# Ordering of the vector and scalar engines' PSUM reads in the RMS-normalised residual steps after the "out" and "down" products

A Trainium2 kernel in raw Bass, reviewed for correctness before it was run.

## The reference

~~~python
import jax, jax.numpy as jnp
from jax import lax
import numpy as np
import math
D_MODEL = 2048
BATCH = 1
SEQ = 256
DEPTH = 1
CHUNK = 64
QUERY_BLOCK = 128
SB_HEADS = 8
SB_HEAD_DIM = 128
MLA_HEADS = 8
MLA_NOPE_DIM = 128
MLA_ROPE_DIM = 64
MLA_V_DIM = 128
MLA_Q_RANK = 768
MLA_KV_RANK = 512
N_BRANCHES = 2
D_FF = -(-8 * D_MODEL // (3 * 256)) * 256
ROPE_THETA = 10000.0
NORM_EPS = 1e-6
NEG_INF = -1e30
SB_WIDTH = SB_HEADS * SB_HEAD_DIM
MLA_QK_DIM = MLA_NOPE_DIM + MLA_ROPE_DIM
IN_WIDTHS = [SB_WIDTH, SB_WIDTH, SB_WIDTH, MLA_Q_RANK, MLA_KV_RANK, MLA_ROPE_DIM, N_BRANCHES * D_MODEL]
D_IN = int(sum(IN_WIDTHS))
IN_OFFSETS = [int(o) for o in np.cumsum(IN_WIDTHS)[:-1]]
def rms_norm(x, g):
    xf = x.astype(jnp.float32)
    y = xf * lax.rsqrt(jnp.mean(xf * xf, axis=-1, keepdims=True) + NORM_EPS)
    return (y * g.astype(jnp.float32)).astype(x.dtype)
def rope(x, positions):
    half = MLA_ROPE_DIM // 2
    inv_freq = ROPE_THETA ** (-jnp.arange(half, dtype=jnp.float32) / half)
    ang = positions.astype(jnp.float32)[..., None] * inv_freq
    if x.ndim == 4:
        ang = ang[:, :, None, :]
    cos, sin = jnp.cos(ang), jnp.sin(ang)
    xf = x.astype(jnp.float32)
    x1, x2 = xf[..., :half], xf[..., half:]
    return jnp.concatenate([x1 * cos - x2 * sin, x2 * cos + x1 * sin], axis=-1).astype(x.dtype)
def to_blocks(t):
    b, s = t.shape[:2]
    return jnp.moveaxis(t.reshape(b, s // QUERY_BLOCK, QUERY_BLOCK, *t.shape[2:]), 1, 0)
def from_blocks(t):
    t = jnp.moveaxis(t, 0, 1)
    return t.reshape(t.shape[0], -1, *t.shape[3:])
def stick_breaking_attention(q, k, v):
    seq = k.shape[1]
    scale = SB_HEAD_DIM ** -0.5
    key_pos = jnp.arange(seq)
    def one_block(args):
        qb, blk = args
        z = jnp.einsum('bqhd,bkhd->bhqk', qb, k).astype(jnp.float32) * scale
        q_pos = blk * QUERY_BLOCK + jnp.arange(QUERY_BLOCK)
        valid = key_pos[None, :] < q_pos[:, None]
        log_keep = jnp.where(valid, jax.nn.log_sigmoid(-z), 0.0)
        log_suffix = lax.cumsum(log_keep, axis=3, reverse=True) - log_keep
        w = jnp.where(valid, jnp.exp(jax.nn.log_sigmoid(z) + log_suffix), 0.0)
        return jnp.einsum('bhqk,bkhd->bqhd', w.astype(v.dtype), v)
    n_blocks = q.shape[1] // QUERY_BLOCK
    return from_blocks(lax.map(one_block, (to_blocks(q), jnp.arange(n_blocks))))
def mla_attention(q_nope, q_rope, k_nope, k_rope, v):
    seq = k_nope.shape[1]
    scale = MLA_QK_DIM ** -0.5
    key_chunk = jnp.arange(seq) // CHUNK
    def one_block(args):
        qn, qr, blk = args
        s = (jnp.einsum('bqhd,bkhd->bhqk', qn, k_nope)
             + jnp.einsum('bqhr,bkr->bhqk', qr, k_rope)).astype(jnp.float32) * scale
        q_chunk = (blk * QUERY_BLOCK + jnp.arange(QUERY_BLOCK)) // CHUNK
        allowed = key_chunk[None, :] <= q_chunk[:, None]
        p = jax.nn.softmax(jnp.where(allowed, s, NEG_INF), axis=-1)
        return jnp.einsum('bhqk,bkhd->bqhd', p.astype(v.dtype), v)
    n_blocks = q_nope.shape[1] // QUERY_BLOCK
    out = lax.map(one_block, (to_blocks(q_nope), to_blocks(q_rope), jnp.arange(n_blocks)))
    return from_blocks(out)
def first_inputs(seed: int = 0) -> dict:
    key = jax.random.key(seed)
    ks = jax.random.split(key, 20)
    f32 = jnp.float32
    def w(k, shape, fan_in):
        return jax.random.normal(k, shape, f32) * fan_in ** -0.5
    def gain(k, dim):
        return 1.0 + 0.1 * jax.random.normal(k, (DEPTH, dim), f32)
    x = jax.random.normal(ks[0], (BATCH, SEQ, D_MODEL), f32)
    offsets = jax.random.randint(ks[1], (BATCH, 1), 0, 4096) * CHUNK
    positions = (offsets + jnp.arange(SEQ, dtype=jnp.int32)[None, :]).astype(jnp.int32)
    return {
        "x": x,
        "positions": positions,
        "norm_pre_mix": gain(ks[2], D_MODEL),
        "w_in": w(ks[3], (DEPTH, D_MODEL, D_IN), D_MODEL),
        "b_gate": 0.1 * jax.random.normal(ks[4], (DEPTH, N_BRANCHES * D_MODEL), f32),
        "q_norm": gain(ks[5], MLA_Q_RANK),
        "w_uq": w(ks[6], (DEPTH, MLA_Q_RANK, MLA_HEADS * MLA_QK_DIM), MLA_Q_RANK),
        "kv_norm": gain(ks[7], MLA_KV_RANK),
        "w_ukv": w(ks[8], (DEPTH, MLA_KV_RANK, MLA_HEADS * (MLA_NOPE_DIM + MLA_V_DIM)), MLA_KV_RANK),
        "w_o_sb": w(ks[9], (DEPTH, SB_WIDTH, D_MODEL), SB_WIDTH),
        "w_o_mla": w(ks[10], (DEPTH, MLA_HEADS * MLA_V_DIM, D_MODEL), MLA_HEADS * MLA_V_DIM),
        "w_out": w(ks[11], (DEPTH, D_MODEL, D_MODEL), D_MODEL),
        "norm_post_mix": gain(ks[12], D_MODEL),
        "norm_pre_ffn": gain(ks[13], D_MODEL),
        "w_gate_up": w(ks[14], (DEPTH, D_MODEL, 2 * D_FF), D_MODEL),
        "w_down": w(ks[15], (DEPTH, D_FF, D_MODEL), D_FF),
        "norm_post_ffn": gain(ks[16], D_MODEL),
    }
def first_block(x, positions, norm_pre_mix, w_in, b_gate, q_norm, w_uq, kv_norm, w_ukv,
              w_o_sb, w_o_mla, w_out, norm_post_mix, norm_pre_ffn, w_gate_up, w_down,
              norm_post_ffn):
    b, s, _ = x.shape
    h = x
    for l in range(DEPTH):
        u = rms_norm(h, norm_pre_mix[l])
        proj = u @ w_in[l]
        q_sb, k_sb, v_sb, q_lat, kv_lat, k_r, gate_logits = jnp.split(proj, IN_OFFSETS, axis=-1)
        q_sb = q_sb.reshape(b, s, SB_HEADS, SB_HEAD_DIM)
        k_sb = k_sb.reshape(b, s, SB_HEADS, SB_HEAD_DIM)
        v_sb = v_sb.reshape(b, s, SB_HEADS, SB_HEAD_DIM)
        y_sb = stick_breaking_attention(q_sb, k_sb, v_sb).reshape(b, s, SB_WIDTH) @ w_o_sb[l]
        q = (rms_norm(q_lat, q_norm[l]) @ w_uq[l]).reshape(b, s, MLA_HEADS, MLA_QK_DIM)
        q_nope, q_rope = q[..., :MLA_NOPE_DIM], rope(q[..., MLA_NOPE_DIM:], positions)
        kv = (rms_norm(kv_lat, kv_norm[l]) @ w_ukv[l]).reshape(b, s, MLA_HEADS, MLA_NOPE_DIM + MLA_V_DIM)
        k_nope, v_mla = kv[..., :MLA_NOPE_DIM], kv[..., MLA_NOPE_DIM:]
        k_rope = rope(k_r, positions)
        y_mla = mla_attention(q_nope, q_rope, k_nope, k_rope, v_mla).reshape(b, s, MLA_HEADS * MLA_V_DIM) @ w_o_mla[l]
        gates = jax.nn.sigmoid((gate_logits + b_gate[l]).astype(jnp.float32)).astype(h.dtype)
        g_sb, g_mla = gates[..., :D_MODEL], gates[..., D_MODEL:]
        mixed = (g_sb * y_sb + g_mla * y_mla) @ w_out[l]
        h = h + rms_norm(mixed, norm_post_mix[l])
        gu = rms_norm(h, norm_pre_ffn[l]) @ w_gate_up[l]
        g, up = gu[..., :D_FF], gu[..., D_FF:]
        h = h + rms_norm((jax.nn.silu(g) * up) @ w_down[l], norm_post_ffn[l])
    return h
DEPTH_2 = 2
GRID_W = 64
N_MIXERS = 2
BLOCK_Q = 128
CHUNK_2 = 128
RMS_EPS = 1e-6
LN_EPS = 1e-5
A_HEADS = 16
A_KV_HEADS = 4
A_HEAD_DIM = D_MODEL // A_HEADS
A_GROUP = A_HEADS // A_KV_HEADS
A_WIDTH = A_HEADS * A_HEAD_DIM
A_KV_WIDTH = A_KV_HEADS * A_HEAD_DIM
A_IN = 2 * A_WIDTH + 2 * A_KV_WIDTH
R_HEADS = 8
R_QK_DIM = D_MODEL // R_HEADS
R_V_DIM = 2 * R_QK_DIM
R_QK_WIDTH = R_HEADS * R_QK_DIM
R_V_WIDTH = R_HEADS * R_V_DIM
R_IN = 2 * R_QK_WIDTH + 2 * R_V_WIDTH
R_DECAY_BASE = 5.0
N_A_LAYERS = (DEPTH_2 + 1) // N_MIXERS
N_R_LAYERS = DEPTH_2 // N_MIXERS
ALPHA = (2.0 * DEPTH_2) ** 0.25
BETA = (8.0 * DEPTH_2) ** -0.25
def axial_rope_tables(seq_len, head_dim):
    rows_n = seq_len // GRID_W
    row = jnp.repeat(jnp.arange(rows_n, dtype=jnp.float32), GRID_W)
    col = jnp.tile(jnp.arange(GRID_W, dtype=jnp.float32), rows_n)
    half = head_dim // 2
    inv_freq = ROPE_THETA ** (-jnp.arange(0, half, 2, dtype=jnp.float32) / half)
    ang_r = row[:, None] * inv_freq
    ang_c = col[:, None] * inv_freq
    ang = jnp.concatenate([ang_r, ang_r, ang_c, ang_c], axis=-1)
    return jnp.cos(ang), jnp.sin(ang)
def apply_rope(x, cos, sin):
    x32 = x.astype(jnp.float32)
    a, b, c, d = jnp.split(x32, 4, axis=-1)
    rot = jnp.concatenate([-b, a, -d, c], axis=-1)
    out = x32 * cos[None, :, None, :] + rot * sin[None, :, None, :]
    return out.astype(x.dtype)
def rms_norm_2(x, gain):
    x32 = x.astype(jnp.float32)
    y = x32 * lax.rsqrt(jnp.mean(x32 * x32, axis=-1, keepdims=True) + RMS_EPS)
    return (y * gain.astype(jnp.float32)).astype(x.dtype)
def layer_norm(x, gain, bias):
    x32 = x.astype(jnp.float32)
    mu = jnp.mean(x32, axis=-1, keepdims=True)
    var = jnp.mean(jnp.square(x32 - mu), axis=-1, keepdims=True)
    y = (x32 - mu) * lax.rsqrt(var + LN_EPS)
    return (y * gain.astype(jnp.float32) + bias.astype(jnp.float32)).astype(x.dtype)
def head_group_norm(x):
    x32 = x.astype(jnp.float32)
    mu = jnp.mean(x32, axis=-1, keepdims=True)
    var = jnp.mean(jnp.square(x32 - mu), axis=-1, keepdims=True)
    return ((x32 - mu) * lax.rsqrt(var + LN_EPS)).astype(x.dtype)
def attention_mixer(h, w_in, q_gain, k_gain, w_out, cos, sin):
    B, S, _ = h.shape
    proj = h @ w_in
    q, k, v, g = jnp.split(proj, [A_WIDTH, A_WIDTH + A_KV_WIDTH, A_WIDTH + 2 * A_KV_WIDTH], axis=-1)
    q = q.reshape(B, S, A_HEADS, A_HEAD_DIM)
    k = k.reshape(B, S, A_KV_HEADS, A_HEAD_DIM)
    v = v.reshape(B, S, A_KV_HEADS, A_HEAD_DIM)
    q = apply_rope(rms_norm_2(q, q_gain), cos, sin) * (A_HEAD_DIM ** -0.5)
    k = apply_rope(rms_norm_2(k, k_gain), cos, sin)
    n_blocks = S // BLOCK_Q
    qb_all = q.reshape(B, n_blocks, BLOCK_Q, A_KV_HEADS, A_GROUP, A_HEAD_DIM).transpose(1, 0, 3, 4, 2, 5)
    def block(qb):
        s = jnp.einsum('bkgqd,bskd->bkgqs', qb, k).astype(jnp.float32)
        p = jax.nn.softmax(s, axis=-1).astype(v.dtype)
        return jnp.einsum('bkgqs,bskd->bkgqd', p, v)
    o = lax.map(block, qb_all)
    o = o.transpose(1, 0, 4, 2, 3, 5).reshape(B, S, A_WIDTH)
    return (o * jax.nn.silu(g)) @ w_out
def chunk_retention(q, k, v, log_g, strict):
    B, S, H, dk = q.shape
    dv = v.shape[-1]
    nc = S // CHUNK_2
    def to_chunks(t):
        return t.reshape(B, nc, CHUNK_2, H, t.shape[-1]).transpose(1, 0, 3, 2, 4)
    qc, kc, vc = to_chunks(q), to_chunks(k), to_chunks(v)
    log_g = log_g.astype(jnp.float32)
    pos = jnp.arange(CHUNK_2, dtype=jnp.float32)
    diff = pos[:, None] - pos[None, :]
    mask = (diff > 0) if strict else (diff >= 0)
    intra_decay = jnp.where(mask[None], jnp.exp(log_g[:, None, None] * jnp.maximum(diff, 0.0)[None]), 0.0)
    q_decay = jnp.exp(log_g[:, None] * (pos + 1.0))[..., None]
    k_decay = jnp.exp(log_g[:, None] * (CHUNK_2 - 1.0 - pos))[..., None]
    chunk_decay = jnp.exp(log_g * CHUNK_2)[:, None, None]
    def step(state, xs):
        qb, kb, vb = xs
        q32, k32, v32 = qb.astype(jnp.float32), kb.astype(jnp.float32), vb.astype(jnp.float32)
        s = jnp.einsum('bhqd,bhkd->bhqk', q32, k32) * intra_decay
        inner = jnp.einsum('bhqk,bhkv->bhqv', s, v32)
        cross = jnp.einsum('bhqd,bhdv->bhqv', q32, state) * q_decay
        new_state = state * chunk_decay + jnp.einsum('bhkd,bhkv->bhdv', k32 * k_decay, v32)
        return new_state, (inner + cross).astype(vb.dtype)
    state0 = jnp.zeros((B, H, dk, dv), jnp.float32)
    _, out = lax.scan(step, state0, (qc, kc, vc))
    return out.transpose(1, 0, 3, 2, 4).reshape(B, S, H, dv)
def retention_mixer(h, w_in, decay_exp, w_out, cos, sin):
    B, S, _ = h.shape
    proj = h @ w_in
    q, k, v, g = jnp.split(proj, [R_QK_WIDTH, 2 * R_QK_WIDTH, 2 * R_QK_WIDTH + R_V_WIDTH], axis=-1)
    q = apply_rope(q.reshape(B, S, R_HEADS, R_QK_DIM), cos, sin)
    k = apply_rope(k.reshape(B, S, R_HEADS, R_QK_DIM), cos, sin) * (R_QK_DIM ** -0.5)
    v = v.reshape(B, S, R_HEADS, R_V_DIM)
    log_g = jnp.log1p(-jnp.exp2(-decay_exp.astype(jnp.float32)))
    fwd = chunk_retention(q, k, v, log_g[0], strict=False)
    bwd = jnp.flip(chunk_retention(jnp.flip(q, 1), jnp.flip(k, 1), jnp.flip(v, 1), log_g[1], strict=True), 1)
    o = head_group_norm(fwd + bwd).reshape(B, S, R_V_WIDTH)
    return (o * jax.nn.silu(g)) @ w_out
def second_inputs(seed: int = 0) -> dict:
    key = jax.random.key(seed)
    ks = jax.random.split(key, 12)
    f32 = jnp.float32
    x = jax.random.normal(ks[0], (BATCH, SEQ, D_MODEL), f32)
    a_col_scale = jnp.concatenate([jnp.ones((A_WIDTH + A_KV_WIDTH,), f32),
                                   jnp.full((A_KV_WIDTH,), BETA, f32),
                                   jnp.ones((A_WIDTH,), f32)])
    attn_w_in = jax.random.normal(ks[1], (N_A_LAYERS, D_MODEL, A_IN), f32) * (D_MODEL ** -0.5) * a_col_scale
    attn_q_gain = 1.0 + 0.02 * jax.random.normal(ks[2], (N_A_LAYERS, A_HEAD_DIM), f32)
    attn_k_gain = 1.0 + 0.02 * jax.random.normal(ks[3], (N_A_LAYERS, A_HEAD_DIM), f32)
    attn_w_out = jax.random.normal(ks[4], (N_A_LAYERS, A_WIDTH, D_MODEL), f32) * (A_WIDTH ** -0.5) * BETA
    r_col_scale = jnp.concatenate([jnp.ones((2 * R_QK_WIDTH,), f32),
                                   jnp.full((R_V_WIDTH,), BETA, f32),
                                   jnp.ones((R_V_WIDTH,), f32)])
    ret_w_in = jax.random.normal(ks[5], (N_R_LAYERS, D_MODEL, R_IN), f32) * (D_MODEL ** -0.5) * r_col_scale
    base = R_DECAY_BASE + jnp.arange(R_HEADS, dtype=f32)
    base2 = jnp.stack([base, base[::-1]], axis=0)
    ret_decay_exp = base2[None] + 0.1 * jax.random.normal(ks[6], (N_R_LAYERS, 2, R_HEADS), f32)
    ret_w_out = jax.random.normal(ks[7], (N_R_LAYERS, R_V_WIDTH, D_MODEL), f32) * (R_V_WIDTH ** -0.5) * BETA
    ln_gain = 1.0 + 0.02 * jax.random.normal(ks[8], (DEPTH_2, D_MODEL), f32)
    ln_bias = 0.02 * jax.random.normal(ks[9], (DEPTH_2, D_MODEL), f32)
    return {"x": x, "attn_w_in": attn_w_in, "attn_q_gain": attn_q_gain, "attn_k_gain": attn_k_gain,
            "attn_w_out": attn_w_out, "ret_w_in": ret_w_in, "ret_decay_exp": ret_decay_exp,
            "ret_w_out": ret_w_out, "ln_gain": ln_gain, "ln_bias": ln_bias}
def second_block(x, attn_w_in, attn_q_gain, attn_k_gain, attn_w_out, ret_w_in, ret_decay_exp,
              ret_w_out, ln_gain, ln_bias):
    S = x.shape[1]
    cos_a, sin_a = axial_rope_tables(S, A_HEAD_DIM)
    cos_r, sin_r = axial_rope_tables(S, R_QK_DIM)
    for i in range(DEPTH_2):
        j = i // N_MIXERS
        if i % N_MIXERS == 0:
            y = attention_mixer(x, attn_w_in[j], attn_q_gain[j], attn_k_gain[j], attn_w_out[j], cos_a, sin_a)
        else:
            y = retention_mixer(x, ret_w_in[j], ret_decay_exp[j], ret_w_out[j], cos_r, sin_r)
        x = layer_norm(ALPHA * x + y, ln_gain[i], ln_bias[i])
    return x
def setup_inputs(seed=0):
    out = dict(first_inputs(seed))
    for name, value in second_inputs(seed + 1).items():
        if name != "x":
            out[name + "_2"] = value
    return out
def reference(
    x, positions, norm_pre_mix, w_in, b_gate, q_norm, w_uq, kv_norm, w_ukv, w_o_sb, w_o_mla,
    w_out, norm_post_mix, norm_pre_ffn, w_gate_up, w_down, norm_post_ffn, attn_w_in_2,
    attn_q_gain_2, attn_k_gain_2, attn_w_out_2, ret_w_in_2, ret_decay_exp_2, ret_w_out_2,
    ln_gain_2, ln_bias_2,
):
    x = first_block(
        x, positions, norm_pre_mix, w_in, b_gate, q_norm, w_uq, kv_norm, w_ukv, w_o_sb, w_o_mla,
        w_out, norm_post_mix, norm_pre_ffn, w_gate_up, w_down, norm_post_ffn,
    )
    return second_block(
        x, attn_w_in_2, attn_q_gain_2, attn_k_gain_2, attn_w_out_2, ret_w_in_2, ret_decay_exp_2,
        ret_w_out_2, ln_gain_2, ln_bias_2,
    )
_drawn_inputs = setup_inputs
def setup_inputs(seed=0):
    import zlib
    import numpy as np
    out = dict(_drawn_inputs(seed))
    spreads = {}
    factors = {'q_norm': 2.935, 'attn_q_gain_2': 8.0, 'attn_k_gain_2': 8.0}
    for name, (base, spread) in spreads.items():
        noise = np.random.default_rng([zlib.crc32(name.encode()), seed]).standard_normal(out[name].shape)
        drawn = base * np.exp(spread * noise) if base else spread * noise
        out[name] = __import__('jax').numpy.asarray(drawn.astype(out[name].dtype))
    for name, factor in factors.items():
        out[name] = (out[name] * factor).astype(out[name].dtype)
    return out
~~~

## The kernel before

This version failed with a data race:

~~~text
PsumBankConflict: PSUM bank conflict (core 0): DVE READ(acc) and the earlier Activation READ(acc) both use PSUM bank 0, partitions 0-31, and nothing orders them: the earlier instruction is Activation instruction #465 and engine DVE is only synchronized with Activation instructions through #464. Two engines may not access one 2048-byte PSUM bank within the same 32-partition quadrant at the same time, reads included and whether or not their bytes overlap (here partitions 0-127 on Activation and 0-127 on DVE): the bank is one single-ported RAM per partition and the hardware does not arbitrate. On trn2 the NEFF runs to completion and NRT reports TRAINIUM_NC_ERROR_TYPE_PSUM_COLLISION (NRT_EXEC_COMPLETED_WITH_ERR, code 1004), a colliding read can return corrupted data and a colliding Activation or DVE write is mostly dropped; measured for every pairing of a PE write, an Activation read or write and a DVE read or write in one block, clean across quadrants and across banks. Order the two with a semaphore wait, or put them on different banks. (neuron-cc's scheduler fences such pairs, in a pass concourse does not run; Tile serializes the accesses to each PSUM bank.)
Prior Instruction I-11080 : ACT Activation wait:S[bank_done]>=1 out=[dt.float32@s0_54_set:[[1024, 128], [1, 512]], dt.float32@ssum_70_set:[[16, 128], [1, 1]]] in=[dt.float32@acc_set:[[2048, 128], [1, 512]], 0, 1, 0] func=ActivationFunctionType.Square  update:S[ss_banks]++1
[cut]
~~~

Parts that the change does not touch are left out, as marked.

~~~python
from contextlib import ExitStack
import numpy as np
import concourse.bass as bass
from concourse import mybir
F32, F32R, I32 = mybir.dt.float32, mybir.dt.float32r, mybir.dt.int32
ALU = mybir.AluOpType
ACT = mybir.ActivationFunctionType
AX = mybir.AxisListType
ds = bass.ds
P = 128
T = 2
TOK = T * P
D = 2048
DK = D // P
SB_H, HD = 8, 128
MLA_H, ROPE, QK_DIM = 8, 64, 192
Q_RANK, KV_RANK = 768, 512
D_FF = 5632
A_H, A_KV = 16, 4
R_H, R_QK, R_V = 8, 256, 512
EPS, LN_EPS = 1e-6, 1e-5
ALPHA = (2.0 * 2) ** 0.25
BIG = -1e30
RSQRT_SEED = float(0x5F3759DF)
ROUND = 12582912.0
PI_F = 3.1415925
R = 4
UE = 1024
CW = 512
UNITS = {}
_n = 0
for _name, _u in [("qk", 4 * 8), ("lat", 3 * 8), ("v", 2 * 8), ("uq", 4 * 3), ("ukv", 4 * 2), ("gate", 8 * 8), ("mix", 4 * 8),
                  ("out", 2 * DK), ("up", 11 * 16), ("down", 2 * D_FF // P), ("aqkv", 6 * 8), ("ag", 4 * 8),
                  ("aout", 2 * DK), ("ret", 4 * 48), ("rout", 2 * 32)]:
    UNITS[_name] = _n
    _n += _u
N_UNITS = _n
BANKED = {"out": 0, "down": 7, "aout": 14, "rout": 21}
DVE_STAGE = {name: i + 1 for i, name in enumerate(('r1', 'ang', 'krot_done', 'rlat', 'mla_end', 'r2', 'attn_end', 'ret_end'))}
ACT_STAGE = {name: i + 1 for i, name in enumerate(('ss_x', 'sines', 'ss_lat', 'kr_hi', 'lg'))}
# ... lines 41 to 88 left out
def build(nc, x, xT, positions, g_pre, w_in, b_gate, g_lat, w_uq, w_ukv, w_o_sb, w_o_mla, w_out, g_post_mix,
# ... lines 90 to 92 left out
    gates_dram = nc.dram_tensor("gates_scratch", (TOK, 2 * D), F32, kind="Internal").ap()
    with ExitStack() as ctx:
# ... lines 95 to 123 left out
        gpre_c = put("gpre_c", [P, DK], F32)
        gffn_c = put("gffn_c", [P, DK], F32)
        glat_c = put("glat_c", [P, 10], F32)
        cos_m = put("cos_m", [P, T, ROPE], F32)
# ... lines 128 to 148 left out
        K = 1024
# ... lines 150 to 164 left out
        W = h0 + 86 * K
# ... lines 166 to 189 left out
        osl1 = place("osl1", [P, 4, TOK], F32R, h0 + 44 * K)
        gbc1 = place("gbc1", [P, D], F32, W)
        tmp1 = place("tmp1", [P, D], F32, W + 8 * K)
        actT = place("actT", [P, 44, TOK], F32, h0 + 16 * K)
        osh2 = place("osh2", [P, 4, TOK], F32R, h0 + 60 * K)
        osl2 = place("osl2", [P, 4, TOK], F32R, h0 + 64 * K)
        gbc2 = place("gbc2", [P, D], F32, h0 + 68 * K)
        tmp2 = place("tmp2", [P, D], F32, h0 + 76 * K)
        aqT = place("aqT", [P, A_H + A_KV, TOK], F32, h0 + 16 * K)
        av = place("av", [P, T, CW], F32, h0 + 36 * K)
# ... lines 200 to 231 left out
        def set_apart(first, places):
            for j, at_kb in enumerate(places):
                apart[first + j] = place(f"apart{first + j}", [P, 2, UE], F32R, h0 + at_kb * K)
        set_apart(UNITS["up"], (102, 16, 24, 32))
        set_apart(UNITS["aqkv"], (24, 32, 40, 48))
        set_apart(UNITS["ret"], (88, 96, 40, 48))
        def halves(slot, n):
# ... lines 239 to 248 left out
        acc = ctx.enter_context(nc.psum_tensor("acc", [P, 2, T, CW], F32))
        aux = ctx.enter_context(nc.psum_tensor("aux", [P, 4, CW], F32))
# ... lines 251 to 253 left out
        def sem(name):
            if name not in names:
                names[name] = ctx.enter_context(nc.semaphore(name))
# ... lines 257 to 262 left out
        def _(sp):
# ... lines 264 to 298 left out
            rows("out", DK, w_out)
            def up(i):
                chunk(UNITS["up"], i, 16, w_gate_up, 8, i * CW)
                chunk(UNITS["up"] + 8, i, 16, w_gate_up, 8, i * CW + D_FF)
            repeat(sp, 11, up)
            rows("down", 44, w_down)
            repeat(sp, 3, lambda i: [chunk(UNITS["aqkv"] + 8 * c, i, 16, a_w_in, 8, i * 1024 + c * CW) for c in range(2)])
            repeat(sp, 4, lambda i: chunk(UNITS["ag"], i, 8, a_w_in, 8, i * CW + 3072))
            rows("aout", DK, a_w_out)
# ... lines 308 to 319 left out
        def _(pool):
# ... lines 321 to 323 left out
            bring("gain_in", [(gpre_c[:], g_pre)])
            bring("consts", [(ident[:], c_ident), (gffn_c[:], g_ffn), (glat_c[:], g_lat),
                             (pos_i[:], positions), (invf[:], c_invf.partition_broadcast(P))])
            bring("masks", [(mask_raw[:, 0:P], c_ntri), (mask_raw[:, P:2 * P], c_nones),
                            (mask_raw[:, 2 * P:5 * P], c_mask_sb), (mask_raw[:, 5 * P:9 * P], c_mask_mla)])
            pool.wait_ge(sem("dve_stage"), DVE_STAGE["mla_end"])
            pool.dma_start(h[:], x.rearrange("(t p) n -> p t n", p=P)).then_inc(sem("x_again"), 16)
            bring("gains_in", [(gbc1[:], g_post_mix.partition_broadcast(P))])
            pool.wait_ge(used, UNITS["up"])
            bring("gains_in", [(gbc2[:], g_post_ffn.partition_broadcast(P))])
            pool.wait_ge(used, UNITS["aqkv"])
            bring("tables_in", [(gtab[:, 0], a_q_gain.partition_broadcast(P)), (gtab[:, 1], a_k_gain.partition_broadcast(P)),
                              (ctab[:, 0], c_cos_a.rearrange("(t p) n -> p t n", p=P)),
# ... lines 337 to 355 left out
        def _(pe):
# ... lines 357 to 640 left out
            rows("out", DK, osh1, osl1, lambda half: pe.wait_ge(sem(f"mix_free{half}"), 4), mix_turned)
            def turn_tile(t, done, name):
                for b in range(4):
                    pe.wait_ge(sem(done), 4 * t + b + 1)
                    for j in range(4):
                        last = pe.transpose(banks[4 * t + b][:, j * P:(j + 1) * P],
                                            h[:, t, (4 * b + j) * P:(4 * b + j + 1) * P], ident[:])
                    last.then_inc(sem(name + "_tr"), 1)
            def first_units(name, phase, done):
                turn_tile(0, done, name)
                for t in range(T):
                    if t == 1:
                        turn_tile(1, done, name)
                    tok = slice(t * P, (t + 1) * P)
                    for u in range(4):
                        slot, turn, n = slot_of(UNITS[phase] + u, 0, 4)
                        hi, lo = halves(slot, n)
                        if t == 0:
# ... lines 659 to 667 left out
            def up_turn(j):
# ... lines 669 to 671 left out
                turn_blocks(s0, 4).then_inc(sem("up_tr"), 1)
            first_units("ffn", "up", "mixer_done")
            def up(i):
                first = isinstance(i, int) and i == 0
                at_least(pe, sem("up_act"), i)
                for u in range(4 if first else 0, 16):
                    if first and u in (4, 6):
                        pe.wait_ge(sem("ffn_xlo"), u // 2 + 5)
                    if u == 8:
                        at_least(pe, sem("up_dve"), i)
                    unit(UNITS["up"] + u, i, 16, u // 8, 2 * (u % 8))
                    if u == 3 and not (isinstance(i, int) and i == 0):
                        up_turn(i - 1)
            repeat(pe, 11, up)
            def up_turned():
                up_turn(10)
                pe.wait_ge(sem("up_cpA"), 11)
                pe.wait_ge(sem("up_cpD"), 11)
            rows("down", 44, osh2, osl2, lambda half: pe.wait_ge(sem("up_dve" if half else "up_act"), 11), up_turned)
            first_units("a", "aqkv", "ffn_done")
            def a_turn(c):
                pe.wait_ge(sem("a_rot"), c + 1)
# ... lines 694 to 696 left out
            def a_q(i):
                for c in range(2):
# ... lines 699 to 701 left out
                    for u in range(4 if first else 0, 8):
                        if first and u in (4, 6):
                            pe.wait_ge(sem("a_xlo"), u // 2 + 5)
                        unit(UNITS["aqkv"] + 8 * c + u, i, 16, c, 2 * u)
                        if u == 7 and not (isinstance(i, int) and i == 0 and c == 0):
                            a_turn(i * 2 + c - 1)
            repeat(pe, 2, a_q)
            for c in range(4, 6):
                pe.wait_ge(sem("a_evA"), c - 1)
                pe.wait_ge(sem("a_evD"), c - 1)
                for u in range(8):
                    unit(UNITS["aqkv"] + 8 * c + u, 0, 8, c % 2, 2 * u)
                    if u == 7:
                        a_turn(c - 1)
# ... lines 716 to 852 left out
        def _(act):
            own = Own(act, act_own)
            A = nc.scalar.activation
# ... lines 856 to 1125 left out
            rows("out", DK, mixT, osh1, mix_turned)
            def bank_ready(name, end, b):
                if b < 7:
                    act.wait_ge(sem("bank_done"), BANKED[name] + b + 1)
                else:
                    act.wait_ge(used, end)
            def squares(name, end, b):
                bank_ready(name, end, b)
                if b >= 4:
                    act.wait_ge(sem("ss_banks"), BANKED[name] // 7 * 8 + b - 3)
                A((s0, s1)[b % 4 // 2][:, b % 2], banks[b], ACT.Square,
                  accum_out=ssum[:, b:b + 1]).then_inc(sem("ss_banks"), 1)
            def hi_of_tile(name, t, b, gain=None):
                act.wait_ge(sem(name + "_tr"), 4 * t + b + 1)
                src, dst = banks[4 * t + b], xh[:, 4 * b:4 * b + 4, t * P:(t + 1) * P]
                if gain is None:
                    last = A(dst, src.rearrange("p (k n) -> p k n", k=4), ACT.Copy)
                else:
                    for k in range(4):
                        last = A(dst[:, k], src[:, k * P:(k + 1) * P], ACT.Copy, scale=gain[:, 4 * b + k:4 * b + k + 1])
                last.then_inc(sem(name + "_xhi"), 1)
            def between(product, n_kt, name, phase, gain=None, normed=True):
                act.wait_ge(sem(product + "_stage"), n_kt)
                for b in range(4):
                    split(UNITS[phase] - R + b, 0, R)
                    if normed:
                        squares(product, UNITS[phase], b)
                if normed:
                    for b in range(4, 8):
                        squares(product, UNITS[phase], b)
                for t in range(T):
                    for b in range(4):
                        hi_of_tile(name, t, b, gain)
            between("out", DK, "ffn", "up", gffn_c)
            def h_squares():
                for t in range(T):
                    act.wait_ge(sem("mixer_done"), 4 * t + 4)
                    act.wait_ge(sem("ss_ffn") if t else sem("ss_banks"), 2 if t else 8)
                    for half in range(2):
                        A((s0, s1)[half][:].rearrange("p a b -> p (a b)"), h[:, t, half * 1024:(half + 1) * 1024], ACT.Square,
                          accum_out=ssum[:, 8 + 2 * t + half:9 + 2 * t + half]).then_inc(sem("ss_ffn"), 1)
            def up_cp(j):
                act.wait_ge(sem("up_tr"), j + 1)
                A(flat(actT[:, ds(j * 4, 2)]), aux[:, 0], ACT.Copy).then_inc(sem("up_cpA"), 1)
            def up(i):
                for u in range(16):
                    split(UNITS["up"] + u, i, 16)
                    if u == 14 and isinstance(i, int) and i == 10:
                        for kt in range(4):
                            stage("down", actT, osh2, kt)
                    if u == 4 and not (isinstance(i, int) and i == 0):
                        up_cp(i - 1)
                    if u == 1 and isinstance(i, int) and i == 0:
                        h_squares()
                    if u == 7:
                        if isinstance(i, int) and i == 0:
                            act.wait_ge(sem("dve_stage"), DVE_STAGE["r2"])
                        act.wait_ge(used, i * 16 + UNITS["up"] + 8)
                        for t in range(T):
                            last = A(s0[:, t], acc[:, 0, t], ACT.Silu, scale=r2[:, t:t + 1])
                        last.then_inc(sem("up_act"), 1)
            repeat(act, 11, up, last=True)
            def up_turned():
                up_cp(10)
                act.wait_ge(sem("up_cpA"), 11)
                act.wait_ge(sem("up_cpD"), 11)
            rows("down", 44, actT, osh2, up_turned)
            between("down", 44, "a", "aqkv")
            def a_ev(c, pair, done):
                act.wait_ge(used, done)
                at_least(act, sem("a_rot"), c)
                A(s0[:, 0], acc[:, pair, 0], ACT.Copy).then_inc(sem("a_evA"), 1)
# ... lines 1198 to 1204 left out
            def a_q(i):
                for c in range(2):
                    for u in range(8):
                        split(UNITS["aqkv"] + 8 * c + u, i, 16)
                    if not (isinstance(i, int) and i == 0 and c == 0):
                        a_cp(i * 2 + c - 1)
                    a_ev(i * 2 + c, c, i * 16 + 8 * (c + 1) + UNITS["aqkv"])
                    a_sq(i * 2 + c)
            repeat(act, 2, a_q)
            for c in range(4, 6):
                for u in range(8):
                    split(UNITS["aqkv"] + 8 * c + u, 0, 8)
                a_cp(c - 1)
                if c == 4:
                    a_ev(c, 0, UNITS["aqkv"] + 40)
                    a_sq(c)
                else:
                    act.wait_ge(used, UNITS["aqkv"] + 48)
                    A(av[:, 0], acc[:, 1, 0], ACT.Copy).then_inc(sem("a_evA"), 1)
            def ag_q(n, e):
# ... lines 1225 to 1353 left out
        def _(dve):
            own = Own(dve, dve_own)
            V = nc.vector
# ... lines 1357 to 1424 left out
            def first_norm():
# ... lines 1426 to 1429 left out
                dve.wait_ge(sem("dve_stage"), DVE_STAGE["r1"])
            def ev(name, dst, src, scale, done):
                dve.wait_ge(used, done)
                V.tensor_scalar(dst, src, scale, None, ALU.mult).then_inc(sem(name), 1)
            def cp(name, dst, src, c):
# ... lines 1435 to 1478 left out
            for c in range(3):
# ... lines 1480 to 1483 left out
                ev("qkv_evD", lat[:, 1, c * 448:(c + 1) * 448], acc[:, 1 - c % 2, 1, 0:448], r1[:, 1:2],
                   UNITS["lat"] + 8 * (c + 1))
            def rotate(dst, tmp, src, cos, sin, half):
                own.mark(V.tensor_tensor(dst, src, cos, ALU.mult))
                own.mark(V.tensor_tensor(tmp[:, :, 0:half], src[:, :, half:2 * half], sin[:, :, 0:half], ALU.mult))
                own.step(V.tensor_tensor(tmp[:, :, half:2 * half], src[:, :, 0:half], sin[:, :, half:2 * half], ALU.mult))
                return V.tensor_tensor(dst, dst, tmp, ALU.add)
            def k_rope():
                dve.wait_ge(sem("qkv_evA"), 7)
# ... lines 1493 to 1570 left out
            def sb_out(n):
                dve.wait_ge(sem("sb_yh"), n + 1)
                V.tensor_tensor(two(yTl, n * 2), aux[:, 2:4, 0:TOK], f32(two(yTh, n * 2)), ALU.subtract).then_inc(sem("sb_y"), 1)
            def gate_ev(i, pair, done):
                dve.wait_ge(sem("bias_in"), 16 * (i + 1) if isinstance(i, int) else i * 16 + 16)
                at_least(dve, sem("gate_out"), i * 16)
                dve.wait_ge(used, done)
                for t in range(T):
                    last = V.scalar_tensor_tensor(s0[:, t], acc[:, pair, t], r1[:, t:t + 1], bias_t[:], ALU.mult, ALU.add)
# ... lines 1580 to 1591 left out
                        if u == 3:
                            sb_rest(n, "sb_hi")
                        if u == 4 and not first:
                            gate_ev(n - 1, 1 - c, n * 8 + UNITS["gate"])
                        if u == 5:
                            sb_rest(n, "sb_w")
            repeat(dve, 2, gates_sb)
            sb_out(3)
            dve.wait_ge(sem("sb_y"), 4)
            for hh in range(2):
                other = slice((1 - hh) * ROPE, (2 - hh) * ROPE)
                V.memset(f32(mqh[other, hh, 1]), 0.0)
                V.memset(f32(mql[other, hh, 1]), 0.0)
            def mla_stage(n, hh, i):
                dve.wait_ge(sem("mla_sthi"), n + 1)
                V.tensor_tensor(mql[:, hh, 0], at(qnT, n), f32(mqh[:, hh, 0]), ALU.subtract)
                half = slice(hh * ROPE, (hh + 1) * ROPE)
                V.tensor_tensor(mql[half, hh, 1], at(qrT[half], i), f32(mqh[half, hh, 1]), ALU.subtract)
                V.tensor_tensor(mql[:, hh, 2], at(knT, n), f32(mqh[:, hh, 2]), ALU.subtract)
                V.tensor_tensor(mql[:, hh, 3].rearrange("p (t d) -> p t d", t=T),
                                vm[:, :, ds(n, 1)].squeeze(2) if not isinstance(n, int) else vm[:, :, n],
                                f32(mqh[:, hh, 3]).rearrange("p (t d) -> p t d", t=T), ALU.subtract).then_inc(sem("mla_stage"), 1)
            def mla_softmax(n):
                dve.wait_ge(sem("mla_s"), n + 1)
                V.tensor_reduce(nmax[:, 0], aux[:, 0].rearrange("p (t k) -> p t k", t=T), AX.X, ALU.max,
                                negate=True).then_inc(sem("mla_max"), 1)
                dve.wait_ge(sem("mla_exp"), n + 1)
                own.step(V.reciprocal(prec[:, 0], psum_[:, 0]))
                for t in range(T):
                    last = V.tensor_scalar(mp[:, t], mp[:, t], prec[:, 0, t:t + 1], None, ALU.mult)
                last.then_inc(sem("mla_norm"), 1)
            def mla_pl(n):
                dve.wait_ge(sem("mla_ph"), n + 1)
                V.tensor_tensor(flat(mpl[:]), aux[:, 1], f32(flat(mph[:])), ALU.subtract).then_inc(sem("mla_pl"), 1)
            def mla_out(n):
                dve.wait_ge(sem("mla_yh"), n + 1)
                V.tensor_tensor(at(yTl, n + 8), aux[:, 2, 0:TOK], f32(at(yTh, n + 8)), ALU.subtract).then_inc(sem("mla_y"), 1)
            def gates_mla(i):
                for c in range(2):
                    n = i * 2 + c
                    mla_stage(n * 2, 0, n)
                    for u in range(8):
                        split(UNITS["gate"] + 32 + 8 * c + u, i, 16)
                        if u == 5:
                            gate_ev(n + 3, 1 - c, n * 8 + UNITS["gate"] + 32)
                        for hh in range(2):
                            if u == 3 * hh + 1:
                                mla_softmax(n * 2 + hh)
                            if u == 3 * hh + 3:
                                mla_pl(n * 2 + hh)
                            if u == 3 * hh + 4:
                                mla_out(n * 2 + hh)
                        if u == 0:
                            mla_stage(n * 2 + 1, 1, n)
            repeat(dve, 2, gates_mla, own)
            gate_ev(7, 1, UNITS["mix"])
            dve.wait_ge(sem("mla_y"), 8)
            V.tensor_copy(mark[:], rs_y[:, 0:1]).then_inc(sem("dve_stage"), 1)
            def mix_cp(j):
                dve.wait_ge(sem("mix_tr"), j + 1)
                V.tensor_copy(flat(mixT[:, ds(j * 4 + 2, 2)]), aux[:, 1]).then_inc(sem("mix_cpD"), 1)
            def mix(i):
                for u in range(8):
                    split(UNITS["mix"] + u, i, 8)
                    if u == 6 and isinstance(i, int) and i == 3:
                        for kt in range(4):
                            stage("out", mixT, osh1, osl1, kt)
                    if u == 4 and not (isinstance(i, int) and i == 0):
                        mix_cp(i - 1)
                    if u == 4:
                        at_least(dve, sem("gate_out"), 16 * 8)
                        dve.wait_ge(sem("gt_in0"), i * 16 + 16)
                        for t in range(T):
                            last = V.tensor_tensor(s0[:, t], acc[:, 0, t], gt[:, 0, t], ALU.mult)
                        last.then_inc(sem("mix_free0"), 1)
                dve.wait_ge(sem("gt_in1"), i * 16 + 16)
                dve.wait_ge(used, i * 8 + UNITS["mix"] + 8)
                for t in range(T):
                    last = V.tensor_tensor(s1[:, t], acc[:, 1, t], gt[:, 1, t], ALU.mult)
                last.then_inc(sem("mix_free1"), 1)
                dve.wait_ge(sem("mix_free1"), i + 1)
                V.tensor_tensor(s0[:], s0[:], s1[:], ALU.add).then_inc(sem("mix_dve"), 1)
            repeat(dve, 4, mix, last=True)
            def mix_turned():
                mix_cp(3)
                dve.wait_ge(sem("mix_cpA"), 4)
                dve.wait_ge(sem("mix_cpD"), 4)
            rows("out", DK, mixT, osh1, osl1, mix_turned)
            def bank_ready(name, end, b):
                if b < 7:
                    dve.wait_ge(sem("bank_done"), BANKED[name] + b + 1)
                else:
                    dve.wait_ge(used, end)
            def lo_of_tile(name, t, b, gain=None):
                dve.wait_ge(sem(name + "_xhi"), 4 * t + b + 1)
                src, tok = banks[4 * t + b], slice(t * P, (t + 1) * P)
                if gain is None:
                    last = V.tensor_tensor(xl[:, 4 * b:4 * b + 4, tok], src.rearrange("p (k n) -> p k n", k=4),
                                           f32(xh[:, 4 * b:4 * b + 4, tok]), ALU.subtract)
                else:
                    for k in range(4):
                        kt = 4 * b + k
                        last = V.scalar_tensor_tensor(xl[:, kt, tok], src[:, k * P:(k + 1) * P], gain[:, kt:kt + 1],
                                                      f32(xh[:, kt, tok]), ALU.mult, ALU.subtract)
                last.then_inc(sem(name + "_xlo"), 1)
            def add_normed(product, n_before, name, phase, gain_row, tmp, done, gain=None):
                def cols(x_, b):
                    return x_[:, b * CW:(b + 1) * CW]
                for t in range(T):
                    for b in range(4):
                        if t == 0:
                            split(UNITS[phase] - R + b, 0, R)
                        bank_ready(product, UNITS[phase], 4 * t + b)
                        if t == 1:
                            dve.wait_ge(sem(done), b + 1)
                        own.mark(V.tensor_tensor(cols(tmp, b), banks[4 * t + b], cols(gain_row, b), ALU.mult))
                        if t == 1 and b:
                            lo_of_tile(name, 0, b - 1, gain)
                    if t == 1:
                        lo_of_tile(name, 0, 3, gain)
                    dve.wait_ge(sem("ss_banks"), n_before + 4 * t + 4)
                    own.step(V.tensor_reduce(rs_t[:, 8 + t:9 + t], ssum[:, 4 * t:4 * t + 4], AX.X, ALU.add))
                    own.step(V.tensor_scalar(rs_v[:, t:t + 1], rs_t[:, 8 + t:9 + t], 1.0 / D, EPS, ALU.mult, ALU.add))
                    rsqrt_one(t, lambda b: None)
                    for b in range(4):
                        V.scalar_tensor_tensor(cols(h[:, t], b), cols(tmp, b), rs_y[:, t:t + 1], cols(h[:, t], b),
                                               ALU.mult, ALU.add).then_inc(sem(done), 1)
                for b in range(4):
                    lo_of_tile(name, 1, b, gain)
            dve.wait_ge(sem("x_again"), 16)
            dve.wait_ge(sem("gains_in"), 16)
            add_normed("out", 0, "ffn", "up", gbc1, tmp1, "mixer_done", gffn_c)
            def ffn_norm():
                dve.wait_ge(sem("ss_ffn"), 4)
                own.step(V.tensor_tensor(ssum[:, 0:2], ssum[:, 8:12:2], ssum[:, 9:13:2], ALU.add))
                own.step(V.tensor_scalar(rs_v[:, 0:2], ssum[:, 0:2], 1.0 / D, EPS, ALU.mult, ALU.add))
                rsqrt(2)
                own.step(V.tensor_copy(r2[:], rs_y[:, 0:2]))
                V.tensor_copy(mark[:], rs_y[:, 0:1]).then_inc(sem("dve_stage"), 1)
            def up_cp(j):
                dve.wait_ge(sem("up_tr"), j + 1)
                V.tensor_copy(flat(actT[:, ds(j * 4 + 2, 2)]), aux[:, 1]).then_inc(sem("up_cpD"), 1)
            def up(i):
                for u in range(16):
                    split(UNITS["up"] + u, i, 16)
                    if u == 14 and isinstance(i, int) and i == 10:
                        for kt in range(4):
                            stage("down", actT, osh2, osl2, kt)
                    if u == 3 and isinstance(i, int) and i == 0:
                        ffn_norm()
                    if u == 4 and not (isinstance(i, int) and i == 0):
                        up_cp(i - 1)
                dve.wait_ge(used, i * 16 + UNITS["up"] + 16)
                dve.wait_ge(sem("up_act"), i + 1)
                for t in range(T):
                    last = V.scalar_tensor_tensor(s0[:, t], acc[:, 1, t], r2[:, t:t + 1], s0[:, t], ALU.mult, ALU.mult)
                last.then_inc(sem("up_dve"), 1)
            repeat(dve, 11, up, last=True)
            def up_turned():
                up_cp(10)
                dve.wait_ge(sem("up_cpA"), 11)
                dve.wait_ge(sem("up_cpD"), 11)
            rows("down", 44, actT, osh2, osl2, up_turned)
            dve.wait_ge(sem("gains_in"), 32)
            add_normed("down", 8, "a", "aqkv", gbc2, tmp2, "ffn_done")
            dve.wait_ge(sem("tables_in"), 64)
            for w in range(2):
                gain = gtab[:, w:w + 1]
                own.mark(V.tensor_tensor(cgs[:, 2 * w], ctab[:, 0], gain.broadcast_to([P, T, HD]), ALU.mult))
                for q in range(4):
                    other = q ^ 1
                    own.mark(V.tensor_tensor(cgs[:, 2 * w + 1, :, 32 * q:32 * q + 32], ctab[:, 1, :, 32 * q:32 * q + 32],
                                             gain[:, :, 32 * other:32 * other + 32].broadcast_to([P, T, 32]), ALU.mult))
            own.wait()
            def a_ev(c, pair, done):
                dve.wait_ge(used, done)
                V.tensor_copy(s0[:, 1], acc[:, pair, 1]).then_inc(sem("a_evD"), 1)
            def heads_rotate(dst, tmp, src, cos, sin, heads, quarter):
                n = 4 * quarter
                dv, sv = (x_.rearrange("p (h d) -> p h d", h=heads) for x_ in (dst, src))
                tv = tmp.rearrange("p (h d) -> p h d", h=heads)
                own.mark(V.tensor_tensor(dv, sv, cos.broadcast_to([P, heads, n]), ALU.mult))
                for q in range(4):
                    other = (q ^ 1) * quarter
                    own.mark(V.tensor_tensor(tv[:, :, q * quarter:(q + 1) * quarter], sv[:, :, other:other + quarter],
                                             sin[:, :, q * quarter:(q + 1) * quarter].broadcast_to([P, heads, quarter]),
                                             ALU.mult))
                own.wait()
                return V.tensor_tensor(dst, dst, tmp, ALU.add)
            def a_norm(c, w):
                dve.wait_ge(sem("a_sq"), c + 1)
                own.step(V.tensor_reduce(ssum[:, 0:8].rearrange("p (t h) -> p t h", t=T),
                                         sqt[:].rearrange("p t (h d) -> p t h d", h=4), AX.X, ALU.add))
                own.step(V.tensor_scalar(rs_v[:, 0:8], ssum[:, 0:8], 1.0 / HD, EPS, ALU.mult, ALU.add))
                rsqrt(8)
                if w == 0:
                    own.step(V.tensor_scalar(rs_y[:, 0:8], rs_y[:, 0:8], HD ** -0.5, None, ALU.mult))
            def a_rotate(c, w, t):
                at_least(dve, sem("a_ctr"), c)
                own.step(heads_rotate(s1[:, t], sqt[:, t], s0[:, t], cgs[:, 2 * w, t:t + 1], cgs[:, 2 * w + 1, t:t + 1], 4, 32))
                v = s1[:, t].rearrange("p (h d) -> p h d", h=4)
                last = V.tensor_tensor(v, v, rs_y[:, 4 * t:4 * t + 4].unsqueeze(2).broadcast_to([P, 4, HD]), ALU.mult)
                if t == 1:
                    last.then_inc(sem("a_rot"), 1)
            def a_cp(c):
                dve.wait_ge(sem("a_ctr"), c + 1)
                V.tensor_copy(flat(aqT[:, ds(c * 4 + 2, 2)]), aux[:, 1]).then_inc(sem("a_cpD"), 1)
            def a_part(base, i, per, c, skip_cp, w):
                for u in range(8):
                    split(base + u, i, per)
                    if u == 0 and not skip_cp:
                        a_norm(c - 1, w)
                    if u in (1, 3) and not skip_cp:
                        a_rotate(c - 1, w, u // 2)
                if not skip_cp:
                    a_cp(c - 1)
            def a_q(i):
                for c in range(2):
                    n = i * 2 + c
                    if c == 0 and isinstance(i, int) and i == 0:
                        for u in range(8):
                            split(UNITS["aqkv"] + u, 0, 16)
                    else:
                        a_part(UNITS["aqkv"] + 8 * c, i, 16, n, False, 0)
                    a_ev(n, c, i * 16 + 8 * (c + 1) + UNITS["aqkv"])
            for i in range(2):
                a_q(i)
            a_part(UNITS["aqkv"] + 32, 0, 8, 4, False, 0)
            a_ev(4, 0, UNITS["aqkv"] + 40)
            a_part(UNITS["aqkv"] + 40, 0, 8, 5, False, 1)
            dve.wait_ge(used, UNITS["aqkv"] + 48)
            V.tensor_copy(av[:, 1], acc[:, 1, 1]).then_inc(sem("a_evD"), 1)
            def ag_q(n, e):
                dve.wait_ge(sem("ag_qh"), n + 1)
                V.tensor_tensor(aql[:, e % 2], at(aqT, n), f32(aqh[:, e % 2]), ALU.subtract).then_inc(sem("ag_q"), 1)
            def ag_max(n, e):
                dve.wait_ge(sem("ag_s"), n + 1)
                V.tensor_reduce(nmax[:, e], aux[:, e % 2].rearrange("p (t k) -> p t k", t=T), AX.X, ALU.max,
                                negate=True).then_inc(sem("ag_max"), 1)
                dve.wait_ge(sem("ag_exp"), n + 1)
                V.reciprocal(prec[:, e], psum_[:, e])
            def ag_pl(n):
                dve.wait_ge(sem("ag_ph"), n + 1)
                V.tensor_tensor(flat(apl[:]), aux[:, 2], f32(flat(aph[:])), ALU.subtract).then_inc(sem("ag_pl"), 1)
            def ag_out(n, e):
                dve.wait_ge(sem("ag_v"), n + 1)
                own.wait()
                for t in range(T):
                    last = V.tensor_scalar(obuf[:, t, e * HD:(e + 1) * HD], aux[:, 3, t * P:(t + 1) * P],
                                           prec[:, e, t:t + 1], None, ALU.mult)
                last.then_inc(sem("ag_o"), 1)
            def ag_cp(j, src):
                dve.wait_ge(sem("ag_ctr"), j + 1)
                V.tensor_copy(flat(agT[:, ds(j * 4 + 2, 2)]), src).then_inc(sem("ag_cpD"), 1)
            def ag_gate(g):
                dve.wait_ge(sem("ag_o"), g * 4 + 4)
                dve.wait_ge(sem("ag_silu"), g + 1)
                at_least(dve, sem("ag_ctr"), g)
                V.tensor_tensor(s1[:], s0[:], obuf[:], ALU.mult).then_inc(sem("ag_gated"), 1)
            def ag(i):
                for c in range(2):
                    g = i * 2 + c
                    first = isinstance(g, int) and g == 0
                    ag_q(g * 4, 0)
                    ag_q(g * 4 + 1, 1)
                    dve.wait_ge(sem("ag_kvh"), g + 1)
                    V.tensor_tensor(kvl[:, c, 0], at(aqT, g + 16), f32(kvh[:, c, 0]), ALU.subtract)
                    V.tensor_tensor(kvl[:, c, 1].rearrange("p (t d) -> p t d", t=T), av[:, :, ds(g * HD, HD)],
                                    f32(kvh[:, c, 1]).rearrange("p (t d) -> p t d", t=T),
                                    ALU.subtract).then_inc(sem("ag_kv"), 1)
# ... lines 1862 to 1889 left out
            rows("aout", DK, agT, osh3, osl3, ag_turned)
            def add_layer_norm(product, end, tab, done, name=None):
                def cols(x_, b):
                    return x_[:, b * CW:(b + 1) * CW]
                def added(t, b):
                    bank_ready(product, end, 4 * t + b)
                    own.mark(V.scalar_tensor_tensor(cols(h[:, t], b), cols(h[:, t], b), float(ALPHA), banks[4 * t + b],
                                                    ALU.mult, ALU.add))
                    return own.now()
                for t in range(T):
# ... lines 1900 to 1919 left out
                    for b in range(4):
                        V.scalar_tensor_tensor(cols(h[:, t], b), cols(h[:, t], b), rs_y[:, t:t + 1], cols(tab[:, 1], b),
                                               ALU.mult, ALU.add).then_inc(sem(done), 1)
                if name:
                    for b in range(4):
# ... lines 1925 to 2034 left out
def constants():
# ... lines 2036 to 2046 left out
    def axial(dim):
        row = np.repeat(np.arange(TOK // 64, dtype=f), 64)
        col = np.tile(np.arange(64, dtype=f), TOK // 64)
# ... lines 2050 to 2064 left out
def kernel(**inputs):
# ... lines 2066 to 2085 left out
    args = {k: nc.dram_tensor(k, v.shape, mybir.dt.from_np(v.dtype), kind="ExternalInput").ap() for k, v in arrays.items()}
    args["out"] = nc.dram_tensor("out", (TOK, D), F32, kind="ExternalOutput").ap()
# ... lines 2088 to 2091 left out
~~~

## The change

After the "out" and "down" products, ScalarE squares each of the eight PSUM banks for the RMS statistic and VectorE multiplies the same bank by the gain row. VectorE now waits for the square of that bank, through `ss_banks`, before it reads the bank, so the two engines visit each bank in turn. The separate wait before the statistic's reduction is dropped because the last per-bank wait of each token tile has the same value. `add_normed` no longer needs the product's name.

~~~diff
--- before.py
+++ after.py
@@ -1693,24 +1693,23 @@
                         kt = 4 * b + k
                         last = V.scalar_tensor_tensor(xl[:, kt, tok], src[:, k * P:(k + 1) * P], gain[:, kt:kt + 1],
                                                       f32(xh[:, kt, tok]), ALU.mult, ALU.subtract)
                 last.then_inc(sem(name + "_xlo"), 1)
-            def add_normed(product, n_before, name, phase, gain_row, tmp, done, gain=None):
+            def add_normed(n_before, name, phase, gain_row, tmp, done, gain=None):
                 def cols(x_, b):
                     return x_[:, b * CW:(b + 1) * CW]
                 for t in range(T):
                     for b in range(4):
                         if t == 0:
                             split(UNITS[phase] - R + b, 0, R)
-                        bank_ready(product, UNITS[phase], 4 * t + b)
+                        dve.wait_ge(sem("ss_banks"), n_before + 4 * t + b + 1)
                         if t == 1:
                             dve.wait_ge(sem(done), b + 1)
                         own.mark(V.tensor_tensor(cols(tmp, b), banks[4 * t + b], cols(gain_row, b), ALU.mult))
                         if t == 1 and b:
                             lo_of_tile(name, 0, b - 1, gain)
                     if t == 1:
                         lo_of_tile(name, 0, 3, gain)
-                    dve.wait_ge(sem("ss_banks"), n_before + 4 * t + 4)
                     own.step(V.tensor_reduce(rs_t[:, 8 + t:9 + t], ssum[:, 4 * t:4 * t + 4], AX.X, ALU.add))
                     own.step(V.tensor_scalar(rs_v[:, t:t + 1], rs_t[:, 8 + t:9 + t], 1.0 / D, EPS, ALU.mult, ALU.add))
                     rsqrt_one(t, lambda b: None)
                     for b in range(4):
@@ -1719,9 +1718,9 @@
                 for b in range(4):
                     lo_of_tile(name, 1, b, gain)
             dve.wait_ge(sem("x_again"), 16)
             dve.wait_ge(sem("gains_in"), 16)
-            add_normed("out", 0, "ffn", "up", gbc1, tmp1, "mixer_done", gffn_c)
+            add_normed(0, "ffn", "up", gbc1, tmp1, "mixer_done", gffn_c)
             def ffn_norm():
                 dve.wait_ge(sem("ss_ffn"), 4)
                 own.step(V.tensor_tensor(ssum[:, 0:2], ssum[:, 8:12:2], ssum[:, 9:13:2], ALU.add))
                 own.step(V.tensor_scalar(rs_v[:, 0:2], ssum[:, 0:2], 1.0 / D, EPS, ALU.mult, ALU.add))
@@ -1752,9 +1751,9 @@
                 dve.wait_ge(sem("up_cpA"), 11)
                 dve.wait_ge(sem("up_cpD"), 11)
             rows("down", 44, actT, osh2, osl2, up_turned)
             dve.wait_ge(sem("gains_in"), 32)
-            add_normed("down", 8, "a", "aqkv", gbc2, tmp2, "ffn_done")
+            add_normed(8, "a", "aqkv", gbc2, tmp2, "ffn_done")
             dve.wait_ge(sem("tables_in"), 64)
             for w in range(2):
                 gain = gtab[:, w:w + 1]
                 own.mark(V.tensor_tensor(cgs[:, 2 * w], ctab[:, 0], gain.broadcast_to([P, T, HD]), ALU.mult))
~~~

## The check

The check is the build for the chip, then a run in the instruction-level simulator with its race detector on. The run must end, and the outputs must be finite and agree with the reference within bounds. The ways it can end:

A. it passes
B. a data race: two accesses to the same memory (SBUF, PSUM or DRAM) that nothing orders, a PSUM bank conflict among them
C. a semaphore race: a wait that different increments can meet, or an increment or clear that is not ordered with a wait and can change what the wait sees
D. deadlock or hang: instructions wait on each other for ever, whether the build finds the cycle, the simulator stops, or the run times out
E. NaN or inf turns up in an output or on the way
F. wrong values: finite, but they differ from the reference by more than the check allows
G. a read of memory that was never written or still holds another tile's data, or an access out of bounds
H. the build refuses the kernel: no space, an operand or instruction that the hardware rules do not allow, or a check of the builder such as low-precision accumulation
I. the chip stops the program with an error

## The review, before the run

**The bank both engines read (the reported conflict).** `squares` reads `banks[b]` on ScalarE and increments `ss_banks` on that same Activation. VectorE now executes `dve.wait_ge(sem("ss_banks"), n_before + 4 * t + b + 1)` before it reads `banks[4 * t + b]`. The Trainium skill's page "PSUM — Partial Sum Buffer" says any two engines on one bank and quadrant collide, two reads included. With this wait, only different banks can be read together: VectorE on bank b, ScalarE on b+1 or later.

**Counts.** Only `squares` increments `ss_banks`, on one in-order engine.
- "out" takes it from 0 to 8. VectorE waits for 1..4, then 5..8, with `n_before` 0.
- "down" takes it from 8 to 16. VectorE waits for 9..12, then 13..16, with `n_before` 8.
- ScalarE's own waits, `BANKED[name] // 7 * 8 + b - 3`, are 1..4 and 9..12. They guard the reuse of `s0`/`s1`.
- `h_squares` waits for 8. No count is off by one.

**VectorE no longer waits on `bank_done` or `used` here.** ScalarE waits on them in `bank_ready` before each square, so the chain is PE write, `bank_done`, square, `ss_banks`, VectorE read. For b=7 the chain starts at `used` reaching `end`. This relies on transitive ordering. The earlier message ("only synchronized with Activation instructions through #464") fits a detector that keeps clocks.

**The removed wait.** `n_before + 4 * t + 4` is exactly the b=3 wait of the same tile. It precedes the `tensor_reduce` of `ssum[:, 4t:4t+4]` in VectorE's program order, so the accumulator outputs are visible.

**Deadlock.** ScalarE runs split 0, square 0, split 1, square 1 and so on, then squares 4..7, then `hi_of_tile`. VectorE runs split 0, wait 1, multiply, split 1 and so on.
- Square b needs only PE and, for b≥4, an earlier square. No square waits for a VectorE multiply.
- If split b+1 on ScalarE needs VectorE's split b, VectorE reaches that without needing square b+1.
- VectorE's first `lo_of_tile(name, 0, 0)` comes at t=1, b=1. It needs `_xhi`≥1, which needs PE's transposes after `done`≥1. VectorE issued that increment at the end of t=0.

**PE reusing the banks.** `turn_tile` waits for `done` ≥ 4t+b+1. That increment follows VectorE's multiplies of the tile, and each multiply follows its square, so the transposes overwrite nothing still being read. `hi_of_tile` waits for `_tr`, and `lo_of_tile` waits for `_xhi`. The visible `u // 2 + 5` waits let units 4 and 6 start only at `_xlo` 7 and 8, so banks 2 and 3 are free before `acc[:, 1]` is written. The waits inside `first_units` are cut.

**`tmp` and `s0`/`s1`.** At t=1 `dve.wait_ge(sem(done), b + 1)` still protects `cols(tmp, b)`. Before the "down" squares, ScalarE waits for `up_cpA` and `up_cpD` at 11 and its last `up_tr`, so PE has read `s0`.

**`ssum`.** `ffn_norm` overwrites columns 0:2 on VectorE. ScalarE waits for `DVE_STAGE["r2"]` before its first Silu, so the "down" squares come later. Columns 8..11 belong to `h_squares`.

**Other bank pairs.**
- `up` splits the engines over `acc[:, 0]` and `acc[:, 1]`.
- `a_ev` splits them over t.
- The copies in `mix_cp`, `up_cp` and `a_cp` use `aux[:, 0]` and `aux[:, 1]`.
- In the visible code of `add_layer_norm`, the bank reads are VectorE's.

**Shapes and numerics.** No arithmetic changes. Both calls pass the new signature in the right order, and VectorE's `bank_ready` remains for `add_layer_norm`.

**Least trusted place.** The earlier run stopped at the first bank of "out", so everything after it in this form of the code was not exercised by that run. That covers the pipelined turn/hi/lo sequence, "down", and the attention and retention phases. The order in which PE signals `bank_done`, the body of `split` and the layer-norm internals are cut from view. The visible waits close the changed region.

Chances: A 0.77, B 0.09, C 0.02, D 0.03, E 0.01, F 0.04, G 0.02, H 0.01, I 0.01.

Forecast: A

## The result

The version failed with a semaphore race.

~~~text
SemaphoreRace: Pool (I-1721) increments semaphore 117:gains_in from 16 to 32 and is not ordered after DVE (I-14429)'s wait for it >= 16, which can be met by Pool (I-1719) (incremented it to 16) and also by this update: on hardware the wait may pass after either.
~~~

## The repair

A later version passed the same check. Against the failing version:

~~~diff
--- before.py
+++ after.py
@@ -323,21 +323,21 @@
                     pool.dma_start(dst, src).then_inc(sem(name), 16)
             bring("gain_in", [(gpre_c[:], g_pre)])
             bring("consts", [(ident[:], c_ident), (gffn_c[:], g_ffn), (glat_c[:], g_lat),
                              (pos_i[:], positions), (invf[:], c_invf.partition_broadcast(P))])
             bring("masks", [(mask_raw[:, 0:P], c_ntri), (mask_raw[:, P:2 * P], c_nones),
                             (mask_raw[:, 2 * P:5 * P], c_mask_sb), (mask_raw[:, 5 * P:9 * P], c_mask_mla)])
             pool.wait_ge(sem("dve_stage"), DVE_STAGE["mla_end"])
             pool.dma_start(h[:], x.rearrange("(t p) n -> p t n", p=P)).then_inc(sem("x_again"), 16)
             bring("gains_in", [(gbc1[:], g_post_mix.partition_broadcast(P))])
-            pool.wait_ge(used, UNITS["up"])
+            pool.wait_ge(sem("mixer_done"), 8)
             bring("gains_in", [(gbc2[:], g_post_ffn.partition_broadcast(P))])
-            pool.wait_ge(used, UNITS["aqkv"])
+            pool.wait_ge(sem("ffn_done"), 8)
             bring("tables_in", [(gtab[:, 0], a_q_gain.partition_broadcast(P)), (gtab[:, 1], a_k_gain.partition_broadcast(P)),
                               (ctab[:, 0], c_cos_a.rearrange("(t p) n -> p t n", p=P)),
                               (ctab[:, 1], c_sin_a.rearrange("(t p) n -> p t n", p=P))])
             pool.wait_ge(sem("dve_stage"), DVE_STAGE["attn_end"])
             bring("gains_in", [(lng1[:, 0], ln_gain[0].partition_broadcast(P)), (lng1[:, 1], ln_bias[0].partition_broadcast(P))])
             pool.wait_ge(sem("attn_done"), 5)
             bring("tables_in", [(rcs[:, 0], c_cos_r.rearrange("(t p) n -> p t n", p=P)),
                               (rcs[:, 1], c_sin_r.rearrange("(t p) n -> p t n", p=P)),
                               (dist[:, 0], c_dist_f.rearrange("(t p) n -> p t n", p=P)),
~~~

## Why

**The fault.** One semaphore, `gains_in`, counts two loads that different waits are meant to tell apart. Pool runs:

- `bring("gains_in", [(gbc1[:], g_post_mix.partition_broadcast(P))])`, which takes it from 0 to 16;
- `pool.wait_ge(used, UNITS["up"])`;
- `bring("gains_in", [(gbc2[:], g_post_ffn.partition_broadcast(P))])`, which takes it from 16 to 32.

DVE runs `dve.wait_ge(sem("gains_in"), 16)` just before `add_normed(0, "ffn", "up", ...)`. That wait is meant for the first load only. The race detector reports that the second increment is not ordered after that wait.

**Why nothing orders the two.** Pool's only gate between the loads is `used`. Other waits, such as `dve.wait_ge(used, i * 16 + UNITS["up"] + 16)`, use `used` as a count of weight units the PE has finished. `used` reaching `UNITS["up"]` therefore says that the "out" product is done. It says nothing about DVE having passed its `gains_in` wait.

A link could come only from work that DVE does after that wait and the PE needs for "out". The candidate is `split(UNITS[phase] - R + b, 0, R)` inside `add_normed`. The printed order suggests that it prepares units R ahead, the first four of "up":

1. In `first_units` the PE works on units `UNITS[phase] + u` for tile 0 before `turn_tile(1, done, name)`.
2. DVE must finish `lo_of_tile(name, 1, b, gain)`, which depends on that turn, before it reaches `split(UNITS["up"] + u, i, 16)`.
3. So units 0 to 3 of "up" must be split before that, which fits the calls inside `add_normed`; if they prepare "up", they do not feed "out".

The tool agrees: the step from 16 to 32 "is not ordered after" DVE's wait, which either increment could meet.

**What the change had to do with it.** The diff touches none of the `gains_in` lines. The fault was already in the text before. The earlier run stopped at a DVE read of bank 0 against a `Square`, most likely before Pool's second load completed. The new `ss_banks` waits removed that stop, and the run went on to this one.

**The repair.** `pool.wait_ge(sem("mixer_done"), 8)` replaces the gate on `used`. `mixer_done` is incremented by DVE inside `add_normed`, four times for each of two tiles, which makes 8. All eight follow the `gains_in` wait in DVE's program order.

The second load is now issued only after DVE has passed the wait for 16 and finished with `gbc1`. At that wait only the first increment can have happened. This is a cure, because it adds the missing order. It adds no cycle that the printed lines show, since of Pool's loads the eight increments need, in those lines, ones that it issued earlier, and the later version passed.

**The other line.** `pool.wait_ge(sem("ffn_done"), 8)` gates `tables_in`, a different semaphore. The message does not need it. The next increment of `gains_in`, after 32, was already behind `DVE_STAGE["attn_end"]`. The line has the same form, a PE count replaced by DVE's completion. Whether it closes another race, for instance over the memory of `gtab` or `ctab`, is not settled, because no run has only one of the two lines.

## On a chip

Possibly, in a narrow window: the Trainium skill's page "DMA: Bandwidth & Descriptors" says that when two DMAs in flight share a semaphore, the later one's early engine completions can fill the count before the earlier data has landed, and DVE would then read a partly loaded `gbc1`. Here that needs the first load to be still unfinished when the "out" product ends, which nothing shown suggests is likely.

## The review in hindsight

The review missed the fault. Its "Counts" section treats only `ss_banks`, and `gains_in` is never mentioned, although both Pool increments, the `used` gate between them and DVE's waits for 16 and 32 are all printed. The step that went wrong is "The visible waits close the changed region." It passes over the `gains_in` wait on the path into `add_normed`, which the diff left alone.

The review noted that the earlier run stopped at the first bank of "out" and that later code was unexercised. It did not turn that into a check of the semaphores still to be incremented there, and gave C only 0.02.

One question would have raised the suspicion: what orders the increment to 32 after the wait for 16? The only candidate, `pool.wait_ge(used, UNITS["up"])`, reports the PE's progress and not DVE's. The body of `split` is left out, but the order of `first_units` against `lo_of_tile` points to look-ahead splits that give no hidden link.

The analysis of `ss_banks` itself was not contradicted: the reported bank conflict did not come back as the first failure.

## What to carry to other kernels

When one semaphore counts several loads, ask of each increment past a waited value what orders it after that wait, and look for a chain that starts from a signal the waiting engine sends after passing it. Progress of a third engine, such as a PE unit count, does not by itself show that the waiter has gone by. When a change removes the first failure of a run, check the untouched semaphores whose later increments or waits lie beyond that point too, since the run never vouched for those.
